# A change to a kernel

A Trainium2 kernel in Tile for eight cores. Each change is traced through the code before it is run; then its result is given, and at the end why.

## The inputs

From the reference program:

~~~python
D_MODEL = 1024
BATCH = 1
SEQ = 512
DEPTH = 1
PLE_DIM = 256
ATTN_WIDTH = D_MODEL // 2
CONV_WIDTH = D_MODEL - ATTN_WIDTH
ATTN_HEAD_DIM = 64
N_ATTN_HEADS = ATTN_WIDTH // (2 * ATTN_HEAD_DIM)
ATTN_V_DIM = 2 * ATTN_HEAD_DIM
QK_COLS = N_ATTN_HEADS * 2 * ATTN_HEAD_DIM
V_COLS = N_ATTN_HEADS * ATTN_V_DIM
IN_COLS = 2 * QK_COLS + V_COLS + 2 * CONV_WIDTH
CONV_KERNEL = 31
ROPE_THETA = 10000.0
Q_BLOCK = 128
N_PEER_HEADS = 8
N_KEYS = 128
N_EXPERTS = N_KEYS * N_KEYS
PEER_TOPK = 16
PEER_QUERY_DIM = 256
PEER_HALF = PEER_QUERY_DIM // 2
PEER_CHUNK = 128
EPS = 1e-6
kernel_name = "hymba_conv_diffattn_peer_ple"
_drawn_inputs = setup_float32
def setup_float32(seed: int = 0) -> dict:
    key = jax.random.key(0)
    ks = jax.random.split(key, 24)
    f32 = jnp.float32
    nrm = lambda k, shape, s: jax.random.normal(k, shape, f32) * s
    gain = lambda k, shape: 1.0 + 0.02 * jax.random.normal(k, shape, f32)
    L, D = DEPTH, D_MODEL
    return {
        "x": nrm(ks[0], (BATCH, SEQ, D), 1.0),
        "p": nrm(ks[1], (DEPTH, BATCH, SEQ, PLE_DIM), 1.0),
        "attn_norm_g": gain(ks[2], (L, D)),
        "w_in": nrm(ks[3], (L, D, IN_COLS), D ** -0.5),
        "lambda_q1": nrm(ks[4], (L, ATTN_HEAD_DIM), 0.1),
        "lambda_k1": nrm(ks[5], (L, ATTN_HEAD_DIM), 0.1),
        "lambda_q2": nrm(ks[6], (L, ATTN_HEAD_DIM), 0.1),
        "lambda_k2": nrm(ks[7], (L, ATTN_HEAD_DIM), 0.1),
        "subln_g": gain(ks[8], (L, ATTN_V_DIM)),
        "conv_w": nrm(ks[9], (L, CONV_KERNEL, CONV_WIDTH), CONV_KERNEL ** -0.5),
        "conv_b": nrm(ks[10], (L, CONV_WIDTH), 0.02),
        "conv_ln_g": gain(ks[11], (L, CONV_WIDTH)),
        "conv_ln_b": nrm(ks[12], (L, CONV_WIDTH), 0.02),
        "w_out": nrm(ks[13], (L, D, D), D ** -0.5),
        "ffn_norm_g": gain(ks[14], (L, D)),
        "peer_wq": nrm(ks[15], (L, D, N_PEER_HEADS * PEER_QUERY_DIM), D ** -0.5),
        "peer_keys": nrm(ks[16], (L, 2, N_KEYS, PEER_HALF), PEER_HALF ** -0.5),
        "peer_u": nrm(ks[17], (L, N_EXPERTS, D), D ** -0.5),
        "peer_v": nrm(ks[18], (L, N_EXPERTS, D), N_PEER_HEADS ** -0.5),
        "ple_norm_g": gain(ks[19], (L, D)),
        "ple_w_gate": nrm(ks[20], (L, D, D), D ** -0.5),
        "ple_w_proj": nrm(ks[21], (L, PLE_DIM, D), PLE_DIM ** -0.5),
        "final_norm_g": gain(ks[22], (D,)),
    }
def setup_float32(seed=0):
    import zlib
    import numpy as np
    out = dict(_drawn_inputs(seed))
    spreads = {}
    factors = {'subln_g': 8.811,
     'conv_ln_g': 10.033,
     'conv_ln_b': 19.228,
     'ffn_norm_g': 7.935,
     'ple_norm_g': 200.0,
     'final_norm_g': 22.378}
    for name, (base, spread) in spreads.items():
        noise = np.random.default_rng([zlib.crc32(name.encode()), seed]).standard_normal(out[name].shape)
        drawn = base * np.exp(spread * noise) if base else spread * noise
        out[name] = __import__('jax').numpy.asarray(drawn.astype(out[name].dtype))
    for name, factor in factors.items():
        out[name] = (out[name] * factor).astype(out[name].dtype)
    return out
def setup_inputs():
    return {k: jnp.asarray(v).astype(jnp.bfloat16) for k, v in setup_float32(0).items()}
~~~

## The kernel

This version passes the check below. Parts that the changes do not touch are left out, as marked.

~~~python
import numpy as np
import ml_dtypes
import concourse.bass as bass
from concourse import mybir
AL = mybir.AluOpType
AF = mybir.ActivationFunctionType
BF = mybir.dt.bfloat16
F32 = mybir.dt.float32
F16 = mybir.dt.float16
U32 = mybir.dt.uint32
AX = mybir.AxisListType
RG = [list(range(8))]
# ... lines 13 to 23 left out
def _tables():
# ... lines 25 to 37 left out
    pair = np.zeros((128, 128), np.float32)
    for a in range(128):
        for b in range(128):
            pair[a, b] = 1.0 if a % 32 == b % 32 else 0.0
    cb = np.concatenate([sel.reshape(128, 64), iot, ir, pair], axis=1).astype(bf)
    codes = []
    for i0, ni, nj in CAND:
        for i in range(i0, i0 + ni):
            for j in range(nj):
                codes.append(i * 16 + j)
    cu = np.concatenate([np.arange(128), np.array(codes)]).astype(np.uint32)
    cu = np.tile(cu[None], (128, 1))
    sc = np.zeros((2, 128, 3), np.float32)
    for s in range(2):
        sc[s, :, 0] = s
        sc[s, :, 1] = 1 - s
        sc[s, :, 2] = 0.0 if s else -BIG
    return tab, cb, cu, sc
CAND = [(0, 1, 16), (1, 1, 8), (2, 2, 5), (4, 4, 3), (8, 8, 1)]
NU = 8
NC = sum(a * b for _, a, b in CAND)
def kernel(tc, ins, outs):
    nc = tc.nc
    V, S, P, T, Y = nc.vector, nc.scalar, nc.gpsimd, nc.tensor, nc.sync
# ... lines 62 to 67 left out
    def after(ins_, other):
        tc.add_manual_dep(ins_.ins, other.ins.name,
                          mybir.DependencyInfo(mybir.DependencyClass.Sync, mybir.DependencyReason.DATA),
                          reason="hold a bulk load back")
    queue = []
    def bulk(out, in_, hold=None):
        d = Y.dma_start(out=out, in_=in_)
        if hold is not None:
            after(d, hold)
        elif len(queue) >= 3:
            after(d, queue[-3])
        queue.append(d)
    def exch(dst, src, pattern, gather=False, **sizes):
        with tc.collective(replica_groups=RG, shared_outs=[dst], sems=1) as cc:
            kw = dict(repeat=pattern) if gather else dict(rearrange=pattern)
            inc = cc.remote_dma_broadcast_einops(dst, src, remote_sem=cc.sems[0], sizes=sizes or None, **kw)
            cc.wait_inc(cc.sems[0], inc, acquire=[dst])
    with tc.sbuf_pool(name="const", bufs=1) as cp, \
# ... lines 86 to 92 left out
        def put(shape, dt=BF):
            return ps.tile(list(shape), dt, name="ut", tag="ut", bufs=2)
        def psm(shape, dt=F32, name="sm"):
            return ps.tile(list(shape), dt, name=name, tag="acc", bufs=2)
        UT = bp.tile([128, 8, 2048], BF, name="UT")
        wo = bp.tile([128, 8, 1024], BF, name="wo", tag="wog")
# ... lines 99 to 109 left out
        cu = cp.tile([128, 128 + NC], U32, name="cu")
        ip = cp.tile([128, 256], BF, name="ip")
        ident, perm = ip[:, 0:128], ip[:, 128:256]
        tri = cp.tile([128, 128], BF, name="tri")
# ... lines 114 to 116 left out
        id2 = cp.tile([128, 64], BF, name="id2")
        wz = cp.tile([128, 256], BF, name="wz")
        id16 = cp.tile([128, 128], F16, name="id16")
        pair, identf = cf[:, 0:128], cf[:, 128:256]
        ones = cp.tile([128, 128], F32, name="ones")
        onesb = cp.tile([128, 1], BF, name="onesb")
        epst = cp.tile([128, 4], F32, name="epst")
        mhalf = cp.tile([128, 4], F32, name="mhalf")
# ... lines 125 to 127 left out
        gT = cp.tile([128, 32], F32, name="gT")
        lnT = gT[:, 24:32]
        gB = cp.tile([128, 2, 256], BF, name="gB")
# ... lines 131 to 135 left out
        sc = cp.tile([128, 3], F32, name="sc")
        cbb = cp.tile([128, 1], BF, name="cbb")
        cbf = cp.tile([128, 1], F32, name="cbf")
        V.memset(oneb[:], 1.0)
        V.memset(wz[:].bitcast(U32), 0)
        P.affine_select(out=ident, in_=oneb[:], pattern=[[1, 128]], compare_op=AL.is_equal, fill=0.0, base=0, channel_multiplier=-1)
        P.affine_select(out=tri[:], in_=wz[:, 0:128], pattern=[[-1, 128]], compare_op=AL.is_ge, fill=-BIG, base=0, channel_multiplier=1)
        V.memset(mhalf[:], -0.5)
        V.memset(epst[:], EPS)
        V.memset(vrow2[:].bitcast(U32), 0)
        V.memset(ones[:], 1.0)
        V.memset(onesb[:], 1.0)
        def pw(ms, nm):
            rs = cp.tile(list(ms.shape), F32, name="rs" + nm)
            P.tensor_tensor(rs[:], ms, mhalf[: ms.shape[0], : ms.shape[1]], AL.pow)
            return rs
        def rstd_from(ss, scale, nm):
            ms = cp.tile([ss.shape[0], ss.shape[1]], F32, name="ms" + nm)
            V.tensor_scalar(ms[:], ss, scale, EPS, AL.mult, AL.add)
            return pw(ms[:], nm)
        uv = ins["peer_u"][0].rearrange("(a p) f -> p a f", p=128)
        ur = [None] * 16
        def load_u(a, hold=None):
            ur[a] = bp.tile([128, 1024], BF, name="uv%d" % a, tag="uv", bufs=16)
            bulk(ur[a][:], uv[:, a], hold)
        ucount = [0]
        def ugrp(n, eng, deep=False):
            for _ in range(n):
                a = ucount[0]
                ucount[0] += 1
                pu = pmm("ut2", (128, 8, 128), BF) if deep and a % 2 else put([128, 8, 128])
                for k in range(8):
                    T.transpose(pu[:, k], ur[a][:, k * 128:(k + 1) * 128], ident)
                dst = UT[:, :, a * 128:(a + 1) * 128]
                if eng == "S" or (eng == "B" and a % 2):
# ... lines 171 to 176 stand in the diff
            tab = pa.tile([128, 4, 97], F16, name="tab")
            tabx = pa.tile([128, 4, 257], F16, name="tabx")
            ctr = pa.tile([128, 4, 257], F16, name="ctr")
            mk = pa.tile([128, 512], BF, name="mk")
            U = pa.tile([128, 544], BF, name="U")
            xv = ins["x"][0]
            for b in range(2):
                Y.dma_start(out=xs[:, b], in_=xv[b * 128:b * 128 + 128, :])
            pid = Y.partition_id()
            s_ = pid % 2
            h_ = pid // 2
            for b in range(2, 4):
                Y.dma_start(out=xs[:, b], in_=xv[b * 128:b * 128 + 128, :])
            S.dma_start(out=tab[:], in_=tab_d[:, :, :])
            P.dma_start(out=vrow[0:8], in_=ins["attn_norm_g"][0].rearrange("(k p) -> k p", p=128))
            S.activation(junk0[:], mhalf[:], AF.Square)
            for i in range(2):
                o = 128 + 64 * i
                V.tensor_copy(ip[:, o:o + 32], ip[:, o - 96:o - 64])
                V.tensor_copy(ip[:, o + 32:o + 64], ip[:, o - 128:o - 96])
            V.tensor_copy(id16[:], ident)
# ... lines 198 to 203 stand in the diff
                src = ip if src is None else src
                for i in range(n):
                    T.matmul(warm[:], src[:, 0:128], src[:, 0:256], start=True, stop=True)
            keep_warm(6, wz)
            s_pe = T.partition_id() % 2
            keep_warm(4, wz)
            Y.dma_start(out=vrow2[0:15], in_=ins["conv_w"][0].rearrange("k c -> (k c)")[0:1920].rearrange("(k p) -> k p", p=128))
            Y.dma_start(out=vrow2[15:16, 0:64], in_=ins["conv_w"][0, 30:31, :])
            Y.dma_start(out=vrow2[16:20], in_=ins["conv_ln_g"][0].rearrange("(k p) -> k p", p=128))
            Y.dma_start(out=vrow2[20:24], in_=ins["conv_ln_b"][0].rearrange("(k p) -> k p", p=128))
            wv = ins["w_in"][0].rearrange("(k p) c -> p k c", p=128)
            Y.dma_start(out=W[:, :, 128:256], in_=wv[:, :, bass.ds(h_ * 128 + 512, 128)])
            Y.dma_start(out=W[:, :, 0:128], in_=wv[:, :, bass.ds(h_ * 128, 128)])
            Y.dma_start(out=sc[:], in_=sc_d[bass.ds(s_, 1), :, :].rearrange("o p b -> (o p) b"))
# ... lines 218 to 232 stand in the diff
            rsx = pa.tile([128, 4], F32, name="rsx")
            junk = pa.tile([128, 1024], BF, name="junk")
            junk2 = pa.tile([128, 1024], BF, name="junk2")
            aT = pa.tile([128, 8, 512], BF, name="aT")
            cs = pa.tile([128, 2, 512], F16, name="cs")
            rr = pa.tile([128, 512], F16, name="rr")
# ... lines 239 to 243 left out
            vt = pa.tile([128, 4, 128], BF, name="vt")
            D = pa.tile([128, 16, 64], BF, name="D")
# ... lines 246 to 248 left out
            on = pa.tile([128, 2, 128], BF, name="on")
            ys = pa.tile([128, 256], BF, name="ys")
            kyr = pa.tile([128, 2, 128], BF, name="kyr")
            pes = []
            pts = {}
            korder = (0, 4, 1, 5, 2, 6, 3, 7)
            def transpose_x(b):
                for hk in range(2):
                    if b % 2 == 0:
                        pts[b // 2, hk] = put([128, 4, 256]) if b < 2 else pmm("pt", (128, 4, 256), BF)
# ... lines 259 to 272 stand in the diff
                V.scalar_tensor_tensor(junk2[:], xs[:, b], 1.0 / 1024, xs[:, b], AL.mult, AL.mult, accum_out=ss[:, b:b + 1])
            def sq_half(b):
                S.activation(junk[:, 0:512], xs[:, b, 0:512], AF.Square, scale=0.03125, accum_out=ss[:, b:b + 1])
# ... lines 276 to 283 stand in the diff
                for b in (2 * hb, 2 * hb + 1):
                    V.tensor_scalar(ctr[:, b], tabx[:, b], rsx[:, b:b + 1], None, AL.mult)
            def proj(out, c0, c1, toks, ks_=korder):
                for k in ks_:
                    T.matmul(out, W[:, k, c0:c1], aT[:, k, toks], start=k == 0, stop=k == 7)
            def tables(hb):
                csP = put([128, 2, 256], F32)
                for b in (2 * hb, 2 * hb + 1):
                    t = (b % 2) * 128
                    for dst, lt in ((csP[:, 0, t:t + 128], ctr[:, b, 0:128]), (csP[:, 1, t:t + 128], ctr[:, b, 128:256]),
                                    (rrP[:, b * 128:b * 128 + 128], ctr[:, b, 256:257].to_broadcast([128, 128]))):
                        T.matmul(dst, lt, id16[:], start=True, stop=True)
                S.copy(cs[:, :, hb * 256:hb * 256 + 256], csP[:])
            def rot(tb, src, c0):
                n = src.shape[-1]
                V.tensor_tensor(u1[:, c0:c0 + n], src, tb[:, 0], AL.mult)
                V.tensor_tensor(u2[:, c0:c0 + n], src, tb[:, 1], AL.mult)
            def rope(out, c0):
                n = out.shape[-1]
                T.matmul(out, ident, u1[:, c0:c0 + n], start=True, stop=False)
# ... lines 304 to 349 stand in the diff
            rot(cs[:, :, bass.ds(s_dv * 256, 256)], pq[:], 0)
# ... lines 351 to 362 stand in the diff
            def v_mm(b):
                for k in range(8):
                    T.matmul(pvv[:, b], aT[:, k, b * 128:(b + 1) * 128], W[:, k, 256:384], start=k == 0, stop=k == 7)
            def score_mm(b, c, tile):
                T.matmul(tile[:, 0:384 + 128 * b], qk[c * 64:c * 64 + 64, b * 128:(b + 1) * 128], qk[c * 64:c * 64 + 64, 256:640 + 128 * b], start=True, stop=True)
            def soft(b, c, tile):
# ... lines 369 to 371 left out
                V.tensor_tensor_reduce(sm[:, 0:n], tile[:, 0:n], mk[:, 512 - n:512] if b == 0 else mk[:], -0.125 / 256, 3.0e38, AL.add, AL.min, mx[:, i:i + 1])
                pe = pa.tile([128, 512], BF, name="pe", bufs=4)
                S.activation(pe[:, 0:n], sm[:, 0:n], AF.Exp, bias=mx[:, i:i + 1], scale=-1.0, accum_out=zz[:, i:i + 1])
                pes.append(pe)
            pS = [pmm("pS"), put([128, 512], F32), pmm("pS"), pmm("pS")]
            for i in range(3):
                score_mm(i // 2, i % 2, pS[i])
            v_mm(0)
            soft(0, 0, pS[0])
            V.scalar_tensor_tensor(U[0:64, 30:542], th[:], 1.0, pccn[0:64, :], AL.add, AL.mult)
# ... lines 382 to 417 stand in the diff
                V.tensor_tensor(rz[:, 2 * b + 1:2 * b + 2], rz[:, 2 * b + 1:2 * b + 2], nlam[:], AL.mult)
                dgp = pa.tile([128, 2, 128], BF, name="dgp", bufs=2)
                for c in range(2):
                    V.tensor_scalar(dgp[:, c], ident, rz[:, 2 * b + c:2 * b + c + 1], None, AL.mult)
# ... lines 422 to 427 left out
            so = pa.tile([128, 2], F32, name="so")
            mso = pa.tile([128, 2], F32, name="mso")
            ro = pa.tile([128, 2], F32, name="ro")
            def pv_mm(b, pcT):
                pO = pmm("pO", (128, 128))
# ... lines 433 to 441 stand in the diff
            dg1 = combine(1)
            S.copy(pcT0[:, 0:3], pT0[:, 0:3])
            pT1 = pmm("pT1", (128, 4, 128))
            pcT1 = tr_p(1, dg1, pT1)
            S.copy(pcT1[:], pT1[:])
            yF = pa.tile([128, 4, 2, 32], BF, name="yF")
            V.tensor_copy(yF[0:64], yR[:, 0::2])
            V.tensor_copy(yF[64:128], yR[:, 1::2])
# ... lines 450 to 455 stand in the diff
                    T.matmul(pst[:, w:w + 1], src[:, k], onesb[:], start=k == 0, stop=k == 3)
            oTs = pa.tile([128, 256], BF, name="oTs")
            pTo = ptp([128, 256])
            st = pa.tile([64, 4], F32, name="st")
            V.tensor_scalar(st[:, 0:2], pst[:], 1.0 / 512, None, AL.mult)
            V.scalar_tensor_tensor(st[:, 2:3], st[:, 0:1], st[:, 0:1], st[:, 1:2], AL.mult, AL.subtract)
            rl = rstd_from(st[:, 2:3], -1.0, "ln")
# ... lines 463 to 492 stand in the diff
            oTv = oT[:].rearrange("p (h s) i -> p h (s i)", s=2)
# ... lines 494 to 506 stand in the diff
            sh = pa.tile([128, 2], F32, name="sh")
            hn = pa.tile([128, 2, 256], BF, name="hn")
            rh = []
# ... lines 510 to 525 stand in the diff
                src = pht[c][:].rearrange("p b (q t) -> p q b t", q=4)
                dst = mTs[c][:].rearrange("p q (b t) -> p q b t", b=2)
                if c:
                    S.copy(dst, src)
                else:
                    V.tensor_copy(dst, src)
            with tc.collective(replica_groups=RG, shared_outs=[t[:] for t in mT], sems=4) as cc:
                incs = [cc.remote_dma_broadcast_einops(mT[i][:], mTs[i // 2][:, i % 2 * 2:i % 2 * 2 + 2], remote_sem=cc.sems[i], repeat="R p q t -> S p R q t") for i in range(4)]
                for i in range(4):
                    cc.wait_inc(cc.sems[i], incs[i], acquire=[mT[i][:]])
            pk = ptp([128, 256])
# ... lines 537 to 543 stand in the diff
            po = pb.tile([64, 256], BF, name="po")
            mvq = [mT[i][:].rearrange("p r q (j i) -> p q j r i", j=4) for i in range(4)]
            mvc = [[mvq[2 * c + q // 2][:, q % 2] for q in range(4)] for c in range(2)]
            ks = [(c, q, 2 * q + c) for c in range(2) for q in range(4)]
            qT = pb.tile([128, 2, 512], BF, name="qT", tag="yr", bufs=2)
# ... lines 549 to 556 left out
            for c in range(2):
                for hb in range(2):
                    sl = slice(hb * 256, hb * 256 + 256)
                    if c == 0:
                        S.copy(qT[:, c, sl], pqs[c][:, sl])
                    else:
                        V.tensor_copy(qT[:, c, sl], pqs[c][:, sl])
            ugrp(1, "S")
            for a in range(NU + 1, 16):
                load_u(a, first if a == NU + 1 else None)
            VV = []
            vv = ins["peer_v"][0].rearrange("(a p) f -> p a f", p=128)
            for b in range(2):
                Y.dma_start(out=po[b * 32:b * 32 + 32], in_=ins["p"][0, 0][bass.ds(pid * 32 + b * 256, 32), :])
            bulk(wp[:], ins["ple_w_proj"][0].rearrange("(k p) c -> p k c", p=128))
            for a in range(16):
                t = bp.tile([128, 1024], BF, name="uv%d" % (a + 16), tag="uv", bufs=16)
                bulk(t[:], vv[:, a])
                VV.append(t)
            wgv = ins["ple_w_gate"][0].rearrange("(k p) c -> p k c", p=128)
            for k in range(8):
                bulk(wg[:, k], wgv[:, k])
            Y.dma_start(out=fing[:], in_=ins["final_norm_g"].rearrange("(q c) -> q c", q=4)[:, None, :].to_broadcast([4, 32, 256]))
            psc = []
            for b in range(2):
# ... lines 582 to 585 left out
                psc.append(pscore)
            sps = []
            for b in range(2):
                sp = pb.tile([128, 2, 2, 128], F32, name="sp", tag="ysd", bufs=2)
                V.scalar_tensor_tensor(sp[:].rearrange("p a c n -> p (a c) n").bitcast(U32), psc[b][:].rearrange("p a c n -> p (a c) n").bitcast(U32),
                                       0xFFFFFF80, cu[:, None, 0:128].to_broadcast([128, 4, 128]), AL.bitwise_and, AL.bitwise_or)
                sps.append(sp)
            gA = pb.tile([128, 16, 512], BF, name="gA")
            def a_tile(e):
                pA = pmm("pA")
                for i, (c, q, k) in enumerate(ks):
                    T.matmul(pA[:].rearrange("p (j r i) -> p j r i", j=4, r=8), UT[:, k, e * 128:(e + 1) * 128], mvc[c][q], start=i == 0, stop=i == 7)
# ... lines 598 to 611 left out
            def topk_b(b):
                sv = svs[b]
                eu = pb.tile([128, 2, 2, 16], U32, name="eu", bufs=2)
                V.tensor_scalar(eu[:], sv[:].bitcast(U32), 127, None, AL.bitwise_and)
                cd = pb.tile([128, 2, NC], F32, name="cd", bufs=2)
                o = 0
                for i0, ni, nj in CAND:
                    V.tensor_tensor(cd[:, :, o:o + ni * nj].rearrange("p q (i j) -> p q i j", i=ni),
                                    sv[:, :, 0, i0:i0 + ni, None].to_broadcast([128, 2, ni, nj]),
                                    sv[:, :, 1, None, 0:nj].to_broadcast([128, 2, ni, nj]), AL.add)
# ... lines 622 to 624 left out
                V.scalar_tensor_tensor(cd[:].bitcast(U32), cd[:].bitcast(U32),
                                       0xFFFFFF00, cu[:, None, 128:128 + NC].to_broadcast([128, 2, NC]), AL.bitwise_and, AL.bitwise_or)
# ... lines 627 to 634 left out
                V.tensor_tensor(gd[:], ct[:], ct[:, :, 0:1].to_broadcast([128, 2, 16]), AL.subtract)
                ge = pb.tile([128, 2, 16], F32, name="ge", bufs=2)
                S.activation(ge[:], gd[:], AF.Exp)
                iu = pb.tile([128, 2, 2, 16], U32, name="iu", bufs=2)
                V.tensor_scalar(iu[:, :, 0], ct[:].bitcast(U32), 4, 15, AL.logical_shift_right, AL.bitwise_and)
                V.tensor_scalar(iu[:, :, 1], ct[:].bitcast(U32), 15, None, AL.bitwise_and)
# ... lines 641 to 643 left out
                V.tensor_tensor(oh[:], ir[:, None, :, :].to_broadcast([128, 4, 16, 16]), iff[:, :, None, :].to_broadcast([128, 4, 16, 16]), AL.is_equal)
                V.tensor_tensor(oh[:], oh[:], ef[:].rearrange("p q c r -> p (q c) r")[:, :, :, None].to_broadcast([128, 4, 16, 16]), AL.mult)
                val = pb.tile([128, 2, 3, 16], BF, name="val", bufs=2)
                with nc.allow_low_precision(reason="integers below 128 are exact in bf16"):
                    V.tensor_reduce(val[:, :, 0:2], oh[:].rearrange("p (q c) r k -> p q c k r", q=2), AX.X, AL.add)
                svs[b] = (ge, val)
            def topk_c(b):
                ge, val = svs[b]
                gz = pb.tile([128, 2], F32, name="gz", bufs=2)
                V.tensor_reduce(gz[:], ge[:], AX.X, AL.add)
                V.reciprocal(gz[:], gz[:])
                V.tensor_tensor(val[:, :, 2], ge[:], gz[:, :, None].to_broadcast([128, 2, 16]), AL.mult)
                return val
            def send_ix(val):
                pvl = ptp([48, 2, 128])
                for q in range(2):
                    T.transpose(pvl[:, q], val[:, q].rearrange("p v k -> p (v k)"), ident)
                vs = pb.tile([48, 8, 2, 16], BF, name="vs", bufs=2)
                S.copy(vs[:].rearrange("p s q i -> p q s i"), pvl[:].rearrange("p q (s i) -> p q s i", s=8))
# ... lines 663 to 665 left out
            def onehots(ix, u):
                oh1 = pb.tile([128, 128, 16], BF, name="oh1", tag="oh1", bufs=2)
                oh2 = pb.tile([128, 128, 16], BF, name="oh2", bufs=2)
                ts_ = slice(u * 16, u * 16 + 16)
                V.tensor_tensor(oh1[:], iotE[:], ix[:, 0:1, ts_].to_broadcast([128, 128, 16]), AL.is_equal)
                V.tensor_tensor(oh2[:], iotE[:], ix[:, 1:2, ts_].to_broadcast([128, 128, 16]), AL.is_equal)
                V.tensor_tensor(oh2[:], oh2[:], ix[:, 2:3, ts_].to_broadcast([128, 128, 16]), AL.mult)
                return oh1, oh2
            def g_mm(Gs, u, oh, part):
                oh1, oh2 = oh
                for t0 in range(part * 8, part * 8 + 8, 4):
                    pg = put([128, 4, 128], F32)
                    for t in range(4):
                        T.matmul(pg[:, t], oh2[:, :, t0 + t], oh1[:, :, t0 + t], start=True, stop=True)
                    S.copy(Gs[:, :, u * 16 + t0:u * 16 + t0 + 4].rearrange("p e t -> p t e"), pg[:])
            Gr = []
            def send_g(Gs):
# ... lines 683 to 689 stand in the diff
                    ugrp(1, "S")
            topk_a(0)
            a_tile(0)
            more()
            a_tile(1)
            more()
            topk_b(0)
            a_tile(2)
            more()
            topk_a(1)
            a_tile(3)
            more()
# ... lines 702 to 704 left out
            more()
            a_tile(5)
            ix0 = send_ix(val0)
            more()
            a_tile(6)
            more()
            a_tile(7)
            more()
            a_tile(8)
            more()
            oa = onehots(ix0, 0)
            val1 = topk_c(1)
            ob = onehots(ix0, 1)
            a_tile(9)
            ix1 = send_ix(val1)
            Gs0 = pb.tile([128, 128, 32], BF, name="Gs", bufs=1)
            g_mm(Gs0, 0, oa, 0)
            a_tile(10)
            g_mm(Gs0, 0, oa, 1)
            a_tile(11)
            g_mm(Gs0, 1, ob, 0)
# ... lines 726 to 731 left out
            for k in range(2):
                T.transpose(ppt[:, k], po[:, k * 128:(k + 1) * 128], ident[0:64, 0:64])
            pT2 = pb.tile([128, 2, 64], BF, name="pT2")
            S.copy(pT2[:], ppt[:])
# ... lines 736 to 742 left out
            for b in range(2):
                for k in range(2):
                    for dq in range(4):
                        T.matmul(pe_[dq * 32:dq * 32 + 32, b], pT2[:, k, b * 32:b * 32 + 32], wp[:, k, dq * 256:dq * 256 + 256],
                                 start=k == 0, stop=k == 1, tile_position=(0, dq * 32))
            eh = pb.tile([128, 2, 256], F32, name="eh", tag="oh", bufs=1)
            S.mul(eh[:], pe_[:], 0.5)
            def make_h(j):
                b, q = divmod(j, 2)
                H = pb.tile([128, 16, 8, 16], BF, name="H", bufs=2)
                for e0 in range(0, 16, 4):
                    V.tensor_tensor(H[:, e0:e0 + 4], gA[:, e0:e0 + 4, j * 128:(j + 1) * 128].rearrange("p e (r i) -> p e r i", r=8),
                                    Gr[b][:, :, e0:e0 + 4, q * 16:(q + 1) * 16].rearrange("p r e i -> p e r i"), AL.mult)
                return H
            ysd, yrr, accs = {}, {}, {}
            def y_mm(j, dh, H, e0=0, e1=16):
# ... lines 759 to 765 left out
                if e1 == 16:
                    if dh:
                        V.tensor_copy(ysd[j][:, 512:1024], pY[:])
                    else:
                        S.copy(ysd[j][:, 0:512], pY[:])
            def y_last(j, H):
                ysd[j] = [pb.tile([128, 512], BF, name="ysl%d" % c, tag=t, bufs=1) for c, t in enumerate(("Gs", "gA"))]
                for dh, c0, c1 in ((0, 0, 512), (1, 512, 768), (1, 768, 1024)):
                    pY = pmm("pY", (128, c1 - c0))
                    for e in range(16):
                        T.matmul(pY[:], H[:, e].rearrange("p r i -> p (r i)"), VV[e][:, c0:c1], start=e == 0, stop=e == 15)
                    (V.tensor_copy if c0 == 768 else S.copy)(ysd[j][dh][:, c0 - dh * 512:c1 - dh * 512], pY[:])
                    if c0 == 0:
# ... lines 779 to 786 left out
            def reduce_y(j):
                b, q = divmod(j, 2)
                if q == 0:
                    accs[b] = psm((128, 256), name="acc")
                for dq in range(4):
                    src = yrr[j][dq // 2][:, dq % 2 * 256:dq % 2 * 256 + 256] if j == 3 else yrr[j][:, dq * 256:dq * 256 + 256]
                    T.matmul(accs[b][dq * 32:dq * 32 + 32, :], sel[:, q], src,
                             start=q == 0, stop=q == 1, tile_position=(0, dq * 32))
            fb = {}
            def fin_pre(b):
                hg = pb.tile([128, 256], BF, name="hg", bufs=2)
                V.tensor_tensor(hg[:], h1[:, b], gB[:, 1], AL.mult)
                fb[b] = hg
            def fin0(b):
                hg = fb[b]
                n2 = pb.tile([128, 256], BF, name="n2", bufs=2)
                V.tensor_tensor(n2[:], accs[b][:], gB[:, 1], AL.mult)
                h2 = pb.tile([128, 256], F32, name="h2", bufs=2)
                V.tensor_tensor(h2[:], accs[b][:], h1[:, b], AL.add)
                fb[b] = (h2, n2, hg)
            def fin1(b):
                h2, n2, hg = fb[b]
                pnt = ptp([128, 2, 128], F32)
                for c in range(2):
                    T.matmul(pnt[:, c], hg[:, c * 128:(c + 1) * 128], ident, start=True, stop=False)
                    T.matmul(pnt[:, c], n2[:, c * 128:(c + 1) * 128], ident, start=False, stop=True)
                nT = pb.tile([128, 8, 32], BF, name="nT", bufs=2)
                S.copy(nT[:].rearrange("p (q c) t -> p c q t", c=2), pnt[:].rearrange("p c (q t) -> p c q t", q=4))
                jk = pb.tile([128, 256], BF, name="jk", bufs=2)
                s1 = pb.tile([128, 1], F32, name="s1", bufs=2)
                V.scalar_tensor_tensor(jk[:], h2[:], 1.0, h2[:], AL.mult, AL.mult, accum_out=s1[:])
                V.tensor_tensor(h2[:], h2[:], eh[:, b], AL.add)
                fb[b] = (h2, nT, jk, s1)
            def fin3(b):
                h2, nT, jk, s1 = fb[b]
                pgt = psm((128, 256), name="pgt")
                for k in range(8):
                    if k == 2:
                        pn = psm((128, 1), name="pn")
                        T.matmul(pn[:], pair, s1[:], start=True, stop=True)
                        ms = cp.tile([128, 1], F32, name="msp%d" % b)
                        V.tensor_scalar(ms[:], pn[:], 4.0 / 1024, 4.0 * EPS, AL.mult, AL.add)
                        r2 = pw(ms[:], "p%d" % b)
                    for dq in range(4):
                        T.matmul(pgt[dq * 32:dq * 32 + 32, :], nT[:, k], wg[:, k, dq * 256:dq * 256 + 256],
                                 start=k == 0, stop=k == 7, tile_position=(0, dq * 32))
                tg = pb.tile([128, 256], F32, name="tg", bufs=2)
                S.activation(tg[:], pgt[:], AF.Tanh, scale=r2[:])
                h3 = pb.tile([128, 256], F32, name="h3", bufs=2)
                V.tensor_tensor(h3[:], tg[:], eh[:, b], AL.mult)
                V.tensor_tensor(h3[:], h3[:], h2[:], AL.add)
                s3 = pb.tile([128, 1], F32, name="s3", bufs=2)
                V.scalar_tensor_tensor(jk[:], h3[:], 1.0, h3[:], AL.mult, AL.mult, accum_out=s3[:])
                fb[b] = (h3, s3)
            def fin4(b):
                h3, s3 = fb[b]
                pn = psm((128, 1), name="pn")
                T.matmul(pn[:], pair, s3[:], start=True, stop=True)
                r3 = rstd_from(pn[:], 1.0 / 1024, "f%d" % b)
                ofs = [pb.tile([64, 256], BF, name="of%d" % c, bufs=2) for c in range(2)]
                ogs = [pb.tile([64, 8, 256], BF, name="og%d" % c, tag="oh1", bufs=2) for c in range(2)]
                for c in range(2):
                    r = slice(c * 64, c * 64 + 64)
                    V.scalar_tensor_tensor(ofs[c][:], h3[r], r3[r], fing[r], AL.mult, AL.mult)
# ... lines 851 to 854 left out
                for dq in range(4):
                    Y.dma_start(out=outs[0][0][b * 256:(b + 1) * 256, dq * 256:dq * 256 + 256].rearrange("(r i) d -> i r d", r=8),
                                in_=ogs[dq // 2][dq % 2 * 32:dq % 2 * 32 + 32])
# ... lines 858 to 885 left out
            keep = psm((128, 256), name="warm")
# ... lines 887 to 893 left out
~~~

## The check

Each version is built for the chip and then run in the instruction-level simulator with its race detector on. The run must end, and the outputs must be finite and agree with the reference within bounds. A version can fail by a data race, a semaphore race, a deadlock, NaN or inf, wrong values, a read of memory that it has not written, or a refusal by the build. The simulator fills memory that was never written with NaN and refuses most reads of bytes that still belong to an earlier tile. Tile gives a tile its slot at its first write; tiles of one tag take their slots in the order in which the code first writes them, while other ready work may be reordered; a deadlock over slots is found when the kernel is built.

## Change 1, to the kernel above

~~~diff
--- before.py
+++ after.py
@@ -171,6 +171,15 @@
                     S.copy(dst, pu[:])
                 else:
                     V.tensor_copy(dst, pu[:])
+        def ugrp_t():
+            a = ucount[0]
+            ucount[0] += 1
+            pu = put([128, 8, 128])
+            for k in range(8):
+                T.transpose(pu[:, k], ur[a][:, k * 128:(k + 1) * 128], ident)
+            def evac(eng):
+                (S.copy if eng == "S" else V.tensor_copy)(UT[:, :, a * 128:(a + 1) * 128], pu[:])
+            return evac
         with tc.sbuf_pool(name="pa", bufs=1) as pa:
             xs = pa.tile([128, 4, 1024], BF, name="xs")
             W = pa.tile([128, 8, 512], BF, name="W")
@@ -198,6 +207,7 @@
             V.tensor_tensor(id2[:], ident[:, 0:64], ident[:, 64:128], AL.add)
             V.tensor_copy(cf[:, 128:256], ident)
             V.memset(U[:].bitcast(U32), 0)
+            V.memset(mk[:].bitcast(U32), 0)
             s_dv = V.partition_id() % 2
             warm = psm((128, 256), name="warm")
             def keep_warm(n, src=None):
@@ -218,15 +228,18 @@
             Y.dma_start(out=W[:, :, 448:512], in_=wv[:, :, bass.ds(pid * 64 + 2048, 64)])
             Y.dma_start(out=W[:, :, 384:448], in_=wv[:, :, bass.ds(pid * 64 + 1536, 64)])
             Y.dma_start(out=W[:, :, 256:384], in_=wv[:, :, bass.ds(h_ * 128 + 1024, 128)])
+            wov = ins["w_out"][0].rearrange("(k p) c -> p k c", p=128)
+            bulk(wo[:, 4], wov[:, 4])
+            load_u(0)
             for i, n in enumerate(["lambda_q1", "lambda_k1", "lambda_q2", "lambda_k2"]):
                 Y.dma_start(out=lamv[:, i], in_=ins[n][0:1, :].to_broadcast([128, 64]))
             Y.dma_start(out=slg[:], in_=ins["subln_g"][0:1, :].to_broadcast([128, 128]))
             Y.dma_start(out=cbb[0:64], in_=ins["conv_b"][0].rearrange("(c o) -> c o", o=1))
             Y.dma_start(out=cbb[64:128], in_=ins["conv_b"][0].rearrange("(c o) -> c o", o=1))
-            wov = ins["w_out"][0].rearrange("(k p) c -> p k c", p=128)
-            for k in range(4):
+            bulk(wo[:, 5], wov[:, 5])
+            load_u(1)
+            for k in (6, 7, 0, 1):
                 bulk(wo[:, k], wov[:, k])
-            load_u(0)
             ss = pa.tile([128, 4], F32, name="ss")
             sb = pa.tile([128, 4], F32, name="sb")
             msx = pa.tile([128, 4], F32, name="msx")
@@ -259,14 +272,14 @@
                     for k in range(4):
                         kk = hk * 4 + k
                         T.transpose(pts[b // 2, hk][:, k, (b % 2) * 128:(b % 2) * 128 + 128], xs[:, b, kk * 128:(kk + 1) * 128], ident)
-            def evac_x(hb, k):
-                for hk in range(2):
-                    kk = hk * 4 + k
-                    dst, src = aT[:, kk, hb * 256:hb * 256 + 256], pts[hb, hk][:, k]
-                    if hk:
-                        S.activation(dst, src, AF.Copy, scale=gT[:, kk:kk + 1])
-                    else:
-                        V.tensor_scalar(dst, src, gT[:, kk:kk + 1], None, AL.mult)
+            def evac_x(hb):
+                V.tensor_copy(aT[:, 0:4, hb * 256:hb * 256 + 256], pts[hb, 0][:])
+                S.copy(aT[:, 4:8, hb * 256:hb * 256 + 256], pts[hb, 1][:])
+            def gain_v(c0, c1):
+                for k in range(8):
+                    V.tensor_scalar(W[:, k, c0:c1], W[:, k, c0:c1], gT[:, k:k + 1], None, AL.mult)
+            def gain(c0, c1):
+                P.tensor_tensor(W[:, :, c0:c1], W[:, :, c0:c1], gT[:, 0:8, None].to_broadcast([128, 8, c1 - c0]), AL.mult)
             def sq_act(b):
                 S.activation(junk[:], xs[:, b], AF.Square, scale=0.03125, accum_out=ss[:, b:b + 1])
             def sq_dve(b):
@@ -276,8 +289,8 @@
                 V.scalar_tensor_tensor(junk2[:, 0:512], xs[:, b, 512:1024], 1.0 / 1024, xs[:, b, 512:1024], AL.mult, AL.mult, accum_out=sb[:, b:b + 1])
             def norm_x(hb):
                 r = slice(hb * 2, hb * 2 + 2)
-                if hb:
-                    P.tensor_tensor(ss[:, r], ss[:, r], sb[:, r], AL.add)
+                h = slice(hb * 2 + 1 - hb, hb * 2 + 2)
+                P.tensor_tensor(ss[:, h], ss[:, h], sb[:, h], AL.add)
                 P.tensor_tensor(msx[:, r], ss[:, r], epst[:, 0:2], AL.add)
                 P.tensor_tensor(rsx[:, r], msx[:, r], mhalf[:, 0:2], AL.pow)
             def ctab(hb):
@@ -304,46 +317,45 @@
                 T.matmul(out, perm, u2[:, c0:c0 + n], start=False, stop=True)
                 S.copy(qk[:, c0:c0 + n], out)
             sq_act(0)
-            sq_dve(1)
             P.tensor_copy(tabx[:, :, 0:128].rearrange("p b (r i) -> p b r i", r=4), tab[:, :, None, 0:32].to_broadcast([128, 4, 4, 32]))
             P.tensor_copy(tabx[:, :, 128:256].rearrange("p b (r i) -> p b r i", r=2), tab[:, :, None, 32:96].to_broadcast([128, 4, 2, 64]))
             P.tensor_copy(tabx[:, :, 256:257], tab[:, :, 96:97])
+            sq_half(1)
             norm_x(0)
-            transpose_x(0)
+            for b in range(4):
+                transpose_x(b)
             pv_ = ptp([128, 8])
             T.transpose(pv_[:], vrow[:], ident[0:8, 0:8])
+            evac_x(0)
+            sq_half(2)
+            sq_half(3)
             V.tensor_copy(gT[:, 0:8], pv_[:])
-            transpose_x(1)
-            transpose_x(2)
-            transpose_x(3)
-            for k in range(4):
-                evac_x(0, k)
-            sq_half(2)
+            norm_x(1)
             ctab(0)
-            sq_half(3)
-            norm_x(1)
             rrP = ptp([128, 512], F32)
             keep_warm(4)
             tables(0)
+            evac_x(1)
             pv2 = psm([128, 24], BF, "pv2")
             T.transpose(pv2[:], vrow2[:], ident[0:24, 0:24])
+            V.tensor_scalar(gT[:, 8:24], pv2[:, 0:16], 0.03125, None, AL.mult)
+            V.tensor_scalar(gT[:, 24:32], pv2[:, 16:24], 0.5, None, AL.mult)
+            gain_v(128, 256)
+            keep_warm(4)
+            ctab(1)
+            tables(1)
+            S.copy(rr[:], rrP[:])
+            P.tensor_tensor(D[:], id2[:, None, :].to_broadcast([128, 16, 64]), gT[:, 8:24, None].to_broadcast([128, 16, 64]), AL.mult)
+            gain(384, 512)
+            gain(256, 384)
+            V.tensor_scalar(mk[:, 256:384], mk[:, 256:384], sc[:, 2:3], None, AL.add)
+            V.tensor_scalar(mk[:, 128:256], tri[:], sc[:, 1:2], None, AL.mult)
+            V.tensor_scalar(mk[:, 384:512], tri[:], sc[:, 0:1], sc[:, 2:3], AL.mult, AL.add)
             pk = pmm("pk")
             proj(pk[:, 0:256], 128, 256, slice(0, 256))
-            S.activation(gT[:, 8:24], pv2[:, 0:16], AF.Copy, scale=0.03125)
-            S.activation(gT[:, 24:32], pv2[:, 16:24], AF.Copy, scale=0.5)
-            P.tensor_tensor(D[:], id2[:, None, :].to_broadcast([128, 16, 64]), gT[:, 8:24, None].to_broadcast([128, 16, 64]), AL.mult)
-            P.memset(mk[:, 0:128], 0.0)
-            P.memset(mk[:, 256:384], 0.0)
-            P.tensor_scalar(mk[:, 256:384], mk[:, 256:384], sc[:, 2:3], None, AL.add)
-            P.tensor_scalar(mk[:, 128:256], tri[:], sc[:, 1:2], None, AL.mult)
-            P.tensor_scalar(mk[:, 384:512], tri[:], sc[:, 0:1], sc[:, 2:3], AL.mult, AL.add)
-            for k in range(4):
-                evac_x(1, k)
-            ctab(1)
+            proj(pk[:, 256:512], 128, 256, slice(256, 512))
+            gain_v(0, 128)
             rot(cs[:, :, 0:256], pk[:, 0:256], 256)
-            tables(1)
-            S.copy(rr[:], rrP[:])
-            proj(pk[:, 256:512], 128, 256, slice(256, 512))
             pq = psm((128, 256), name="pq")
             proj(pq[:], 0, 128, bass.ds(s_pe * 256, 256))
             rot(cs[:, :, 256:512], pk[:, 256:512], 512)
@@ -351,12 +363,12 @@
             rk = pmm("rk")
             rope(rk[:, 0:256], 256)
             pcc = pmm("pcc")
-            proj(pcc[:], 384, 512, slice(0, 512), korder[0:3])
+            proj(pcc[:], 384, 512, slice(0, 512), korder[0:2])
             rope(rk[:, 256:512], 512)
-            proj(pcc[:], 384, 512, slice(0, 512), korder[3:6])
+            proj(pcc[:], 384, 512, slice(0, 512), korder[2:4])
             rq = psm((128, 256), name="rq")
             rope(rq[:], 0)
-            proj(pcc[:], 384, 512, slice(0, 512), korder[6:8])
+            proj(pcc[:], 384, 512, slice(0, 512), korder[4:8])
             V.tensor_tensor(pccn[:], pcc[:], rr[:], AL.mult)
             S.activation(th[:], pccn[64:128, :], AF.Tanh, scale=0.03125)
             pvv = put((128, 4, 128), F32)
@@ -382,36 +394,33 @@
             V.tensor_copy(U[64:128, 0:541], U[0:64, 1:542])
             soft(0, 1, pS[1])
             score_mm(1, 1, pS[3])
-            for b in range(1, 4):
-                v_mm(b)
+            v_mm(1)
             pyc = psm((128, 256), name="pyc")
             for t in range(16):
                 for b in range(2):
                     T.matmul(pyc[b * 64:b * 64 + 64, :], D[:, t], U[:, b * 256 + 2 * t:b * 256 + 2 * t + 256], start=t == 0, stop=t == 15)
             soft(1, 0, pS[2])
             soft(1, 1, pS[3])
-            V.tensor_tensor(vt[:], pvv[:], rsx[:, :, None].to_broadcast([128, 4, 128]), AL.mult)
             lj = pa.tile([128, 64], F32, name="lj")
             for i in range(2):
                 V.scalar_tensor_tensor(lj[:], lamv[:, 2 * i], 1.0, lamv[:, 2 * i + 1], AL.mult, AL.mult, accum_out=lam[:, i:i + 1])
             S.activation(lam[:], lam[:], AF.Exp)
             V.tensor_scalar(slg[:], slg[:], 0.8, None, AL.mult)
             V.tensor_copy(cbf[:], cbb[:])
-            V.tensor_scalar(ys[:], pyc[:], cbf[:], None, AL.add)
+            ysd_ = V.tensor_scalar(ys[:], pyc[:], cbf[:], None, AL.add)
             exch(yR[:], ys[:], "R (h p) (S i) -> S p R h i", h=2, S=8)
-            for k in range(4, 8):
-                bulk(wo[:, k], wov[:, k])
             Y.dma_start(out=cb[:], in_=cb_d[:, :])
+            for i, n in enumerate(["ffn_norm_g", "ple_norm_g"]):
+                Y.dma_start(out=gB[:, i], in_=ins[n][0].rearrange("(q c) -> q c", q=4)[:, None, :].to_broadcast([4, 32, 256]))
             x2 = xv.rearrange("(b t) d -> t b d", b=2)
             for dq in range(4):
                 Y.dma_start(out=xo[dq * 32:dq * 32 + 32], in_=x2[bass.ds(pid * 32, 32), :, dq * 256:dq * 256 + 256])
-            for i, n in enumerate(["ffn_norm_g", "ple_norm_g"]):
-                Y.dma_start(out=gB[:, i], in_=ins[n][0].rearrange("(q c) -> q c", q=4)[:, None, :].to_broadcast([4, 32, 256]))
-            load_u(1)
+            for k in (2, 3):
+                bulk(wo[:, k], wov[:, k], ysd_ if k == 2 else None)
+            for a in range(2, 4):
+                load_u(a)
             bulk(kyr[:], ins["peer_keys"][0].rearrange("c n d -> n c d"))
             bulk(wq[:], ins["peer_wq"][0].rearrange("(k p) c -> p k c", p=128))
-            for a in range(2, 4):
-                load_u(a)
             V.scalar_tensor_tensor(nlam[:], lam[:, 1:2], -0.2, lam[:, 0:1], AL.add, AL.subtract)
             def combine(b):
                 V.reciprocal(rz[:, 2 * b:2 * b + 2], zz[:, 2 * b:2 * b + 2])
@@ -433,9 +442,9 @@
                 for kb in range(3 + b):
                     T.matmul(pO[:], pcT[:, kb], vt[:, kb], start=kb == 0, stop=kb == 2 + b)
                 S.activation(junk[:, b * 128:b * 128 + 128], pO[:], AF.Square, scale=128 ** -0.5, accum_out=so[:, b:b + 1])
-                P.tensor_tensor(mso[:, b:b + 1], so[:, b:b + 1], epst[:, 0:1], AL.add)
-                P.tensor_tensor(ro[:, b:b + 1], mso[:, b:b + 1], mhalf[:, 0:1], AL.pow)
                 return pO
+            v_mm(2)
+            v_mm(3)
             dg0 = combine(0)
             pT0 = ptp((128, 4, 128), F32)
             pcT0 = tr_p(0, dg0, pT0)
@@ -450,6 +459,9 @@
             yv = yF[:].rearrange("p k b i -> p k (b i)")
             yq = pa.tile([128, 4, 64], BF, name="yq")
             V.tensor_tensor(yq[:], yv, yv, AL.mult)
+            V.tensor_tensor(vt[:], pvv[:], rsx[:, :, None].to_broadcast([128, 4, 128]), AL.mult)
+            u0 = ugrp_t()
+            u0("S")
             pst = psm([64, 2])
             for w, src in ((0, yv), (1, yq)):
                 for k in range(4):
@@ -463,30 +475,32 @@
             yg = pa.tile([128, 4, 64], F32, name="yg")
             dg = pa.tile([64, 2, 64], F32, name="dg")
             V.tensor_scalar(dg[:, 1], identf[0:64, 0:64], st[:, 0:1], None, AL.mult)
+            pO0 = pv_mm(0, pcT0)
+            pO1 = pv_mm(1, pcT1)
+            P.tensor_tensor(mso[:], so[:], epst[:, 0:2], AL.add)
+            P.tensor_tensor(ro[:], mso[:], mhalf[:, 0:2], AL.pow)
             pbc = psm((128, 2, 64), name="pbc")
             T.matmul(pbc[:, 1], ones[0:64, :], dg[:, 1], start=True, stop=True)
-            pO0 = pv_mm(0, pcT0)
-            pO1 = pv_mm(1, pcT1)
             V.tensor_tensor(yg[:], yv, pbc[:, 1:2, :].to_broadcast([128, 4, 64]), AL.subtract)
-            V.tensor_tensor(yg[:], yg[:], lnT[:, 0:4, None].to_broadcast([128, 4, 64]), AL.mult)
             V.tensor_scalar(dg[:, 0], identf[0:64, 0:64], rl[:], None, AL.mult)
             T.matmul(pbc[:, 0], ones[0:64, :], dg[:, 0], start=True, stop=True)
-            warm = psm((128, 256), name="warm")
-            keep_warm(8)
-            V.tensor_tensor(yg[:], yg[:], pbc[:, 0:1, :].to_broadcast([128, 4, 64]), AL.mult)
-            V.tensor_tensor(yg[:], yg[:], lnT[:, 4:8, None].to_broadcast([128, 4, 64]), AL.add)
+            V.tensor_tensor(yg[:], yg[:], lnT[:, 0:4, None].to_broadcast([128, 4, 64]), AL.mult)
+            u0 = ugrp_t()
             for b, pO in ((0, pO0), (1, pO1)):
                 V.scalar_tensor_tensor(on[:, b], pO[:], ro[:, b:b + 1], slg[:], AL.mult, AL.mult)
                 T.transpose(pTo[:, b * 128:b * 128 + 128], on[:, b], ident)
             send = S.copy(oTs[:], pTo[:])
+            V.tensor_tensor(yg[:], yg[:], pbc[:, 0:1, :].to_broadcast([128, 4, 64]), AL.mult)
+            V.tensor_tensor(yg[:], yg[:], lnT[:, 4:8, None].to_broadcast([128, 4, 64]), AL.add)
+            yt = pa.tile([128, 4, 64], F32, name="yt")
+            S.activation(yt[:], yg[:], AF.Tanh)
+            u0("S")
             exch(oT[:], oTs[:], "R p (S i) -> S p R i", S=8)
             for a in range(4, 7):
                 load_u(a, send if a == 4 else None)
             V.tensor_copy(cf[:, 0:128], cb[:, 448:576])
-            yt = pa.tile([128, 4, 64], F32, name="yt")
-            S.activation(yt[:], yg[:], AF.Tanh)
-            ugrp(2, "S")
-            keep_warm(4)
+            warm = psm((128, 256), name="warm")
+            keep_warm(7)
             yc = pa.tile([128, 4, 64], BF, name="yc")
             V.scalar_tensor_tensor(yc[:], yt[:], 1.0, yg[:], AL.add, AL.mult)
             P.tensor_copy(iotE[:], iot[:, :, None].to_broadcast([128, 128, 16]))
@@ -494,13 +508,13 @@
             phs = [pmm("ph", (128, 256)) for b in range(2)]
             for b in range(2):
                 T.matmul(phs[b][:], ident, xo[:, b], start=True, stop=False)
-            for kh in range(2):
+            for kh in (4, 0):
                 for b in range(2):
-                    for k in range(kh * 4, kh * 4 + 4):
+                    for k in range(kh, kh + 4):
                         lt = oTv[:, k] if k < 4 else yc[:, k - 4]
                         for dq in range(4):
                             T.matmul(phs[b][dq * 32:dq * 32 + 32, :], lt[:, b * 32:b * 32 + 32], wo[:, k, dq * 256:dq * 256 + 256],
-                                     start=False, stop=k == 7, tile_position=(0, dq * 32))
+                                     start=False, stop=k == 3, tile_position=(0, dq * 32))
             bulk(cu[:], cu_d[:, :])
             for a in range(7, NU + 1):
                 load_u(a)
@@ -510,16 +524,16 @@
             pss = psm([128, 2])
             for b in range(2):
                 S.activation(junk[:, b * 256:b * 256 + 256], phs[b][:], AF.Square, scale=0.03125, accum_out=sh[:, b:b + 1])
-                T.matmul(pss[:, b:b + 1], pair, sh[:, b:b + 1], start=True, stop=True)
                 V.tensor_tensor(hn[:, b], phs[b][:], gB[:, 0], AL.mult)
-                rh.append(rstd_from(pss[:, b:b + 1], 1.0, "h%d" % b))
+            T.matmul(pss[:], pair, sh[:], start=True, stop=True)
+            rh = rstd_from(pss[:], 1.0, "h")
             for b in range(2):
                 V.tensor_copy(h1[:, b], phs[b][:])
             ugrp(1, "S")
             drh = pa.tile([128, 2, 128], BF, name="drh")
             pht = [pmm("pht", (128, 2, 128)) for c in range(2)]
             for b in range(2):
-                V.tensor_scalar(drh[:, b], ident, rh[b][:], None, AL.mult)
+                V.tensor_scalar(drh[:, b], ident, rh[:, b:b + 1], None, AL.mult)
             for c in range(2):
                 for b in range(2):
                     T.matmul(pht[c][:, b], hn[:, b, c * 128:(c + 1) * 128], drh[:, b], start=True, stop=True)
@@ -537,7 +551,7 @@
             for c in range(2):
                 T.transpose(pk[:, c * 128:(c + 1) * 128], kyr[:, c], ident)
             V.tensor_copy(kyT[:].rearrange("p c n -> p (c n)"), pk[:])
-            ugrp(NU - 3, "B", deep=True)
+            ugrp(2, "B", deep=True)
         with tc.sbuf_pool(name="pb", bufs=1, reuse_waits="tile") as pb:
             wg = bp.tile([128, 8, 1024], BF, name="wg", tag="wog")
             wp = pb.tile([128, 2, 1024], BF, name="wp")
@@ -683,7 +697,7 @@
                 g = pb.tile([128, 8, 16, 32], BF, name="Gr", bufs=2)
                 exch(g[:].rearrange("p r e t -> p r (e t)"), Gs[:].rearrange("p (s e) t -> p s (e t)", s=8), "R p S f -> S p R f")
                 Gr.append(g)
-            left = [15 - NU]
+            left = [16 - 6]
             def more():
                 if left[0]:
                     left[0] -= 1
~~~

### Trace

1. Hunks in order.
 - New `ugrp_t`: takes `a` from `ucount`, a `put` tile (tag "ut", 2 bufs), 8 transposes, and a deferred copy into `UT`.
 - `V.memset(mk)` added.
 - `wov`, `wo` loads and `load_u(0)`, `load_u(1)` moved earlier; `wo` order is now 4,5,6,7,0,1.
 - `evac_x` copies without the gain; `gain_v` and `gain` scale `W` in place.
 - `norm_x` changes its slices.
 - The front phase is reordered: `sq_half(1..3)`, `gT` copies on V, and `mk` built on V.
 - `pcc` pieces become 2/2/4.
 - `v_mm(2)`, `v_mm(3)` and `vt` move later; the loads get the hold `ysd_`; `mso`/`ro` are done once for two columns.
 - `u0` is used twice, replacing `ugrp(2, "S")`; `warm` is reallocated later.
 - `kh in (4, 0)` with stop at k==3.
 - `rh` becomes one [128, 2] tile.
 - `ugrp(NU - 3, "B", deep=True)` becomes `ugrp(2, ...)`.
 - `left` goes from `[15 - NU]` to `[16 - 6]`.

2. `norm_x`. For hb=0, `h = slice(1, 2)`: ss column 1 gets sb column 1, both from `sq_half(1)`; column 0 is whole from `sq_act(0)`. For hb=1, `slice(2, 4)`: columns 2 and 3 come from `sq_half(2)` and `sq_half(3)`, placed before `norm_x(1)`. No unwritten `sb` column is read.

3. Is every `W` column scaled once before its projection? `gain_v(128, 256)` precedes `proj(pk..., 128, 256)`; `gain(384, 512)` precedes `pcc`; `gain(256, 384)` precedes `v_mm(0)`; `gain_v(0, 128)` precedes `pq`. The four ranges cover 0..511 once each. `gT[:, 0:8]` is copied from `pv_` before them. Moving the per-k gain from `aT` to `W` leaves each product the same apart from bf16 rounding. `gain` on P has only SBUF operands, which meets the Trainium skill's PSUM page: GpSimd has no PSUM access.

4. `mk`. The memset covers all 512 columns as 256 uint32 words. Then 256:384 gets sc column 2, and 128:256 and 384:512 are built from `tri`. Columns 0:128 stay zero, as the removed `P.memset` left them. `sc` is loaded by DMA earlier in the code.

5. PSUM slots at the front. "ut" in first-write order: pts[0,0], pts[0,1], csP, csP, pS[1], pvv. The first two are released by `evac_x(0)`, ahead of `tables(0)`. "acc": warm, pv2, pq, rq. warm ends at the new `keep_warm(4)` and pv2 at the two V scalings, both ahead of pq and rq. `pv_` ends at the gT copy before `rrP` is written. No cycle appears.

6. `pvv`. `v_mm(0)`, `(1)`, `(2)`, `(3)` share one bank, each with start at k==0. A start clears the bank's bits but not its data, and each earlier group is complete by then because matmuls complete in program order, so sums 0..2 stay. `vt` is written before `pv_mm(0, pcT0)` reads it. The first `u0` tile needs one "ut" slot; pS[1] was last read by `soft(0, 1)`. The second takes the slot of pvv, whose reader `vt` comes first. That closes.

7. Output projection. `phs[b]` starts with the ident matmul, then k = 4,5,6,7,0,1,2,3 accumulate. wo chunks 4,5 then 6,7,0,1 then 2,3 are all loaded. `yc` is written before the loop. A different order of sums is harmless.

8. `rh`. `pss[:]` is [128, 2]; `rstd_from` makes [128, 2] tiles, `mhalf[:128, :2]` fits, and `rh[:, b:b+1]` is a [128,1] scalar. `ro` needs both columns of `so`, and both `pv_mm` calls precede it. `keep_warm` reads the name `warm`; the new tile is assigned before the printed `keep_warm(7)`.

9. Do the holds on Y form a cycle? `ysd_` needs pyc, `cbf`, `D` and `U`; their loads (`cbb`, `vrow2`, `W`) are issued on Y before the held `wo[:, 2]`. No cycle.

10. Now the count of `UT` groups. Before: 2 + 1 + 5 + 1 + 7 = 16. After: `u0` gives a=0 and a=1; `ugrp(1, "S")` gives a=2; `ugrp(2, "B", deep=True)` gives 3 and 4; `ugrp(1, "S")` in pb gives 5. That is 6, so `left = 10` is the right number of groups still owed: 6..15. `left` is only a cap, though; each call to `more()` makes one group.

11. How many calls exist? After `a_tile(0)`, `(1)`, `(2)`, `(3)`: four, groups 6,7,8,9. Then three unprinted lines and a `more()`: group 10. After `ix0 = send_ix(val0)`: 11. After `a_tile(6)`: 12; `a_tile(7)`: 13; `a_tile(8)`: 14. That is nine. The passing code needed seven, so its last two calls did nothing.

12. Could the three unprinted lines 702 to 704 hold the tenth? They have to supply `val0`, the second `topk_b` that `topk_c(1)` unpacks, and by the sequence `a_tile(4)`, which fills them. After `a_tile(9)`, `a_tile(10)` and `a_tile(11)` the printed lines have no `more()`. Lines 726 to 731 and 736 to 742 are left out and might hold one; no printed line shows it.

13. Are the groups in time? Group 5 exists before `a_tile(0)`, and group e+6 follows `a_tile(e)`; tiles up to 14 are covered. For e=15, `a_tile` reads `UT[:, k, 1920:2048]`. `y_last` runs `for e in range(16)` and `make_h` reads `gA` for e 0..15, so tile 15 is needed. The only writers of those columns are `ugrp` or `ugrp_t` with a=15, and on the printed calls `ucount` stops at 15 groups (0..14). `UT` has no earlier writer there, so the matmul's stationary operand is memory that was never written.

14. Slots of "uv": VV[15] takes a slot released by an `ur` tile. `ur[15]` without a transpose is held only by its load, so nothing hangs.

15. Weighing. The front reordering closes in steps 2 to 9. The count fault does not depend on the schedule: ten groups owed, nine printed calls. It is met at `a_tile(15)`, before any output is compared, and should appear as a read of never-written SBUF; NaN downstream would be its consequence. The remaining doubt is a tenth `more()` in an unprinted line. The forecast is a failure by an unwritten read.

Verdict before the run: it reads memory that it has not written, or goes out of bounds (chance of passing: 27 in 100).

### Result

The version read memory that it had not written, or went out of bounds.

~~~text
concourse.bass_interp.WorkerFailure: Worker process crashed during simulation: 1 (exit code 1), 2 (exit code 1), 3 (exit code 1), 4 (exit code 1), 5 (exit code 1), 6 (exit code 1), 7 (exit code 1), 8 (exit code 1)
Worker 1 raised RuntimeError: Attempt to read data for sbuf tensor UT_105 (id: 6) accessed memory that's uninitialized
(The other workers' errors are in this exception's `raised`, and on stderr.)
~~~

## Trying a fix

Steps 10 to 13 found this fault. `UT_105` is the tile `UT`: six groups made early and nine `more()` calls write groups 0 to 14, although `left` allows ten. Group 15 is needed by tile 15. A tenth call after `a_tile(9)` keeps the change's six early groups.

~~~diff
--- before.py
+++ after.py
@@ -731,4 +731,5 @@
             ob = onehots(ix0, 1)
             a_tile(9)
+            more()
             ix1 = send_ix(val1)
             Gs0 = pb.tile([128, 128, 32], BF, name="Gs", bufs=1)
~~~

The tenth call makes group 15 and brings `left` to zero, so all 2048 columns of `UT` are written before tile 15. It takes one more "ut" tile ahead of `g_mm`, emptied on S without waiting for the one-hots, so no slot cycle is visible. It also frees `ur[15]` for `VV[15]`. The first fault may still hide one in the reordered front or the later exchanges; the printed lines show none, so a pass is likely. Chance of passing: 86 in 100.

The patched version passed the check.

The run confirms that a tenth `more()` is enough; the patched version was not run on a chip. The patch cures the fault: the last block of `UT` now has a writer. It gives up no part of the change and adds only the waits of the block that it makes. The try's sentence that the call frees `ur[15]` is wrong: without the call only its load held that tile, as step 14 says, and with it a tile that takes that slot also waits for the transposes. Making a third block in `ugrp(2, "B", deep=True)`, with one fewer owed in `left`, would be another place to mend; no run tested it.

## Why change 1 failed

Every column of `UT` has to be written before a matmul reads it; the rule comes from the check, which refuses a read of memory never written. In the passing kernel the nine printed calls exceeded the seven blocks owed, so the last two did nothing; the change owes ten, one more than those calls can make. By the code, a chip would multiply whatever those bytes held and give wrong sums for the last 1/16 of each core's experts; not run.

The trace in hindsight. The forecast was right, and by the real cause. Steps 10 and 11 decided it, and step 13 placed the gap. Step 12 rested on left-out lines: it placed `a_tile(4)` there and left open a tenth `more()`. The runs settle that doubt for any call in time for the read, since the message reports unwritten bytes of `UT` and one added call is enough to pass. The reordering that steps 2 to 9 examined is all kept in the patched version, which passed.

To carry over. When a change moves work from fixed calls to a capped helper such as `more()`, count the helper's call sites against the new debt; raising the cap adds no call.
